# A change to a kernel

A Trainium2 kernel in Tile. Each change is traced through the code before it is run; then its result is given, and at the end why.

## The inputs

From the reference program:

~~~python
D_MODEL = 1024
BATCH = 1
SEQ = 256
DEPTH = 2
D_MIX = D_MODEL
D_FF = 2816
NSA_HEADS = 8
NSA_KV_GROUPS = 2
NSA_HEAD_DIM = 64
NSA_GROUP_SIZE = NSA_HEADS // NSA_KV_GROUPS
NSA_OUT = NSA_HEADS * NSA_HEAD_DIM
NSA_KV_DIM = NSA_KV_GROUPS * NSA_HEAD_DIM
CMP_BLOCK = 32
CMP_STRIDE = 16
SLC_BLOCK = 64
SLC_TOPK = 8
WINDOW = 512
Q_BLOCK = 128
POOL_WINDOWS = (2, 4, 8, 16)
POOL_GROUPS = 4
POOL_GROUP_DIM = 64
POOL_DIM = POOL_GROUPS * POOL_GROUP_DIM
GLA_HEADS = 4
GLA_KEY_DIM = 32
GLA_VAL_DIM = 64
GLA_GATE_RANK = 16
GLA_TAU = 16.0
GLA_CHUNK = 64
GLA_QK = GLA_HEADS * GLA_KEY_DIM
GLA_OUT = GLA_HEADS * GLA_VAL_DIM
IN_SPLITS = (NSA_OUT, NSA_KV_DIM, NSA_KV_DIM, NSA_KV_DIM, NSA_KV_DIM, NSA_KV_DIM, NSA_KV_DIM,
             3 * NSA_HEADS, POOL_DIM, GLA_QK, GLA_QK, GLA_OUT, GLA_GATE_RANK, GLA_OUT)
D_IN = NSA_OUT + 6 * NSA_KV_DIM + 3 * NSA_HEADS + POOL_DIM + 2 * GLA_QK + 2 * GLA_OUT + GLA_GATE_RANK
ALPHA = (2.0 * DEPTH) ** 0.25
LN_EPS = 1e-5
def setup_inputs(seed=0):
    out = dict(first_inputs(seed))
    for name, value in second_inputs(seed + 1).items():
        if name != "x":
            out[name + "_2"] = value
    return out
def setup_inputs(seed=0):
    import zlib
    import numpy as np
    out = dict(_drawn_inputs(seed))
    spreads = {}
    factors = {'gla_ba': 4.08, 'gla_norm_g': 3.192}
    for name, (base, spread) in spreads.items():
        noise = np.random.default_rng([zlib.crc32(name.encode()), seed]).standard_normal(out[name].shape)
        drawn = base * np.exp(spread * noise) if base else spread * noise
        out[name] = __import__('jax').numpy.asarray(drawn.astype(out[name].dtype))
    for name, factor in factors.items():
        out[name] = (out[name] * factor).astype(out[name].dtype)
    return out
~~~

## The kernel

This version passes the check below. Parts that the changes do not touch are left out, as marked.

~~~python
import math
from contextlib import contextmanager
import numpy as np
import concourse.bass as bass
import concourse.tile as tile
from concourse import mybir
from concourse._compat import with_exitstack
F32 = mybir.dt.float32
F32R = mybir.dt.float32r
BF16 = mybir.dt.bfloat16
I32 = mybir.dt.int32
AF = mybir.ActivationFunctionType
ALU = mybir.AluOpType
AX = mybir.AxisListType
PSUM = bass.MemoryType.PSUM
P = 128
T = 256
NT = 2
D = 1024
KD = D // P
HB = 512
ALPHA = 4.0 ** 0.25
LN_EPS = 1e-5
UNIT = 2048
ALL3 = (slice(None),) * 3
POOL_WINDOWS = (2, 4, 8, 16)
NEG = -1e30
LEVELS = (2, 4, 8, 16, 32, 64, 128)
ROPE_THETA = np.float32(500000.0)
RMS_EPS = 1e-6
def host_consts():
    i = np.arange(P)
    tok = np.arange(T)
    parts = {"eye": np.eye(P)}
    parts["causal"] = np.where(i[None, :] <= i[:, None], 0.0, NEG)
    ends = 16 * np.arange(16) + 31
    cmpm = np.where((ends[None, :] <= tok[:, None]) & (np.arange(16)[None, :] < 15), 0.0, NEG)
    parts["cmpm"] = np.concatenate([np.tile(cmpm[t * P:(t + 1) * P], (1, 4)) for t in range(NT)], axis=1)
# ... lines 39 to 69 left out
    parts["last"] = np.tile(i[:, None] == P - 1, (1, P))
# ... lines 71 to 76 left out
    at, pos = 0, {}
    for k, v in parts.items():
        pos[k] = (at, v.shape[1])
        at += v.shape[1]
    return np.concatenate([v.astype(np.float32) for v in parts.values()], axis=1), pos
class Core:
    def __init__(self, ctx, tc, aps):
        self.tc, self.nc, self.a = tc, tc.nc, aps
        pool = lambda name, bufs, **k: ctx.enter_context(tc.tile_pool(name=name, bufs=bufs, **k))
        self.cp = pool("cp", 1)
        self.raw = pool("raw", 2)
        self.wp = pool("wp", 3)
        self.xp = pool("xp", 1)
        self.sp = pool("sp", 4)
        self.pm = pool("pm", 4, space=PSUM)
        nc = self.nc
        self.pos = aps["pos"]
        self.eye = self.const("eye")
        with self.phase("init", 2):
            self.init()
    def init(self):
        nc = self.nc
        self.eyeb = self.cp.tile([P, P], BF16, name="eyeb")
        nc.vector.tensor_copy(self.eyeb, self.eye)
        self.causal = self.cp.tile([P, P], BF16, name="causal")
        self.cmpm = self.cp.tile([P, 2 * 64], BF16, name="cmpm")
        self.glam = self.cp.tile([P, P], I32, name="glam")
# ... lines 104 to 107 left out
        self.chunkm = self.cp.tile([P, P], BF16, name="chunkm")
        nc.vector.tensor_copy(self.chunkm, self.const("chunkm", tmp=True))
        self.after = self.cp.tile([P, 2 * P], BF16, name="after")
        nc.vector.tensor_copy(self.after, self.const("after", tmp=True))
        self.sel = self.cp.tile([24, 8, P], BF16, name="sel")
# ... lines 113 to 115 left out
    def const_ap(self, name):
        at, n = self.pos[name]
        return self.a["consts"][:, at:at + n]
    def const(self, name, tmp=False):
        at, n = self.pos[name]
        t = self.t4([P, n], name) if tmp else self.cp.tile([P, n], F32, name="c_" + name)
        self.nc.sync.dma_start(t, self.a["consts"][:, at:at + n])
        return t
    @contextmanager
    def phase(self, name, t4=0, t2=0, t1=0, npy=4):
        with self.tc.tile_pool(name=name, bufs=1) as p, self.tc.tile_pool(name=name + "_ps", bufs=4, space=PSUM) as ps:
            old = getattr(self, "gp", None), getattr(self, "nt", None), getattr(self, "py", None), getattr(self, "npy", 4)
            self.gp, self.nt, self.py, self.npy = p, (t4, t2, t1), ps, npy
            yield p
            self.gp, self.nt, self.py, self.npy = old
    def t4(self, shape, name, dt=F32):
        return self.gp.tile(shape, dt, tag="t4", name=name, bufs=self.nt[0])
    def t2(self, shape, name, dt=F32):
        return self.gp.tile(shape, dt, tag="t2", name=name, bufs=self.nt[1])
    def t1(self, shape, name, dt=F32):
        return self.gp.tile(shape, dt, tag="t1", name=name, bufs=self.nt[2])
    def s(self, shape, name):
        return self.sp.tile(shape, F32, tag="s", name=name, bufs=36)
    def ps(self, name="pm"):
        return self.pm.tile([P, HB], F32, tag="pm", name=name)
    def psy(self, name="py", tag="py"):
        return self.py.tile([P, HB], F32, tag=tag, name=name, bufs=self.npy if tag == "py" else 4 - self.npy)
    def unit(self, parts, shape):
        nc = self.nc
        n = shape[0] * shape[1]
        raw = self.raw.tile([P, UNIT], F32, name="raw")
        hi = self.wp.tile([P, UNIT], F32R, name="whi")
        lo = self.wp.tile([P, UNIT], F32R, name="wlo")
        v = lambda t: t[:, :n].rearrange("p (a b) -> p a b", a=shape[0])
        for ix, src in parts:
            nc.sync.dma_start(v(raw)[ix], src)
        nc.scalar.activation(hi[:, :n], raw[:, :n], AF.Copy)
        nc.vector.tensor_tensor(lo[:, :n], raw[:, :n], hi[:, :n].bitcast(F32), op=ALU.subtract)
        return v(hi), v(lo)
    def kcols(self, w, c0, n):
        return w[:, c0:c0 + n].rearrange("(k p) c -> p k c", p=P)
    def kunit(self, w, c0, n):
        return self.unit([(ALL3, self.kcols(w, c0, n))], (KD, n))
    def runit(self, w, r0, nr):
        return self.unit([(ALL3, w[r0:r0 + nr * P, :].rearrange("(a p) c -> p a c", p=P))], (nr, D))
    def mm_b(self, out, w, x, c0, n=P):
        nc = self.nc
        (wh, wl), (xh, xl) = w, x
        for k in range(KD):
            for i, (a, b) in enumerate(((wh, xh), (wh, xl), (wl, xh))):
                nc.tensor.matmul(out, a[:, k, c0:c0 + n], b[:, k, :], start=(k == 0 and i == 0),
                                 stop=(k == KD - 1 and i == 2))
    def mm_a(self, out, x, t, w, c0, n):
        nc = self.nc
        (wh, wl), (xh, xl) = w, x
        ts = slice(t * P, (t + 1) * P)
        for k in range(KD):
            for i, (a, b) in enumerate(((xh, wh), (xh, wl), (xl, wh))):
                nc.tensor.matmul(out, a[:, k, ts], b[:, k, c0:c0 + n], start=(k == 0 and i == 0),
                                 stop=(k == KD - 1 and i == 2))
    def split(self, hi, lo, src):
        nc = self.nc
        nc.scalar.activation(hi, src, AF.Copy)
        nc.vector.tensor_tensor(lo, src, hi.bitcast(F32), op=ALU.subtract)
    def new_xT(self):
        return (self.xp.tile([P, KD, T], F32R, name="xTh"), self.xp.tile([P, KD, T], F32R, name="xTl"))
    def to_xT(self, xT, x, t):
        nc = self.nc
        for half in range(2):
            ps = self.psy()
            for j in range(4):
                k = 4 * half + j
                nc.tensor.transpose(ps[:, j * P:(j + 1) * P], x[:, k * P:(k + 1) * P], self.eye)
            s = slice(4 * half, 4 * half + 4)
            ts = slice(t * P, (t + 1) * P)
            self.split(xT[0][:, s, ts], xT[1][:, s, ts], ps.rearrange("p (k t) -> p k t", k=4))
    def rows(self, src, n, name):
        t = self.t4([P, n], name)
        self.nc.sync.dma_start(t, bass.AP(tensor=src.tensor, offset=src.offset, ap=[[0, P], [1, n]]))
        return t
    def rstd(self, var, eps, n=1, scale=1.0):
        nc = self.nc
        t = lambda name: self.s([P, n], name)
        v, y, h, e = t("rv"), t("ry"), t("rh"), t("re")
        nc.vector.tensor_scalar(v, var, scale, eps, op0=ALU.mult, op1=ALU.add)
        nc.vector.tensor_scalar(y.bitcast(I32), v.bitcast(I32), -0.5, float(0x5F3759DF), op0=ALU.mult, op1=ALU.add)
        nc.vector.tensor_scalar(h, v, -0.5, None, op0=ALU.mult)
        for _ in range(3):
            if n == 1:
                nc.vector.scalar_tensor_tensor(e, y, y, h, op0=ALU.mult, op1=ALU.mult)
            else:
                nc.vector.tensor_tensor(e, y, y, op=ALU.mult)
                nc.vector.tensor_tensor(e, e, h, op=ALU.mult)
            nc.vector.scalar_tensor_tensor(y, e, 1.5, y, op0=ALU.add, op1=ALU.mult)
        return y
    def rows_of(self, cols):
        nc = self.nc
        b = self.sp.tile([P, 3, 8], BF16, tag="s", name="parts", bufs=36)
        d = self.s([P, 8], "rest")
        nc.vector.tensor_copy(b[:, 0], cols)
        nc.vector.tensor_tensor(d, cols, b[:, 0], op=ALU.subtract)
        nc.vector.tensor_copy(b[:, 1], d)
        nc.vector.tensor_tensor(d, d, b[:, 1], op=ALU.subtract)
        nc.vector.tensor_copy(b[:, 2], d)
        ps = self.py.tile([24, P], BF16, tag="py", name="pr", bufs=self.npy)
        nc.tensor.transpose(ps, b.rearrange("p a q -> p (a q)"), self.eyeb)
        r = self.sp.tile([24, P], BF16, name="rows", bufs=4)
        nc.vector.tensor_copy(r, ps)
        return r
    def ln(self, x, ys, coef, g, b, xT):
        nc = self.nc
        for t in range(NT):
            v = self.t4([P, D], "lnv")
            st = self.s([P, 2, 6], "st")
            ax = self.t4([P, D], "ax")
            nc.gpsimd.tensor_scalar(ax, x[:, t], ALPHA, None, op0=ALU.mult)
            for h in range(2):
                s = slice(h * HB, (h + 1) * HB)
                nc.vector.scalar_tensor_tensor(v[:, s], ys[t][h], coef, ax[:, s], op0=ALU.mult, op1=ALU.add)
                nc.vector.bn_stats(st[:, h], v[:, s])
            mv = self.s([P, 2], "mv")
            nc.vector.bn_aggr(mv, st)
            r = self.rstd(mv[:, 1:2], LN_EPS)
            nc.vector.tensor_scalar(v, v, mv[:, 0:1], r, op0=ALU.subtract, op1=ALU.mult)
            nc.vector.tensor_tensor(v, v, g, op=ALU.mult)
            nc.vector.tensor_tensor(x[:, t], v, b, op=ALU.add)
            self.to_xT(xT, x[:, t], t)
    def down(self, ys, h, w, first, last):
        nc = self.nc
        (hh, hl), (wh, wl) = h, w
        nj = wh.shape[1]
        for j in range(nj):
            for t in range(NT):
                ts = slice(t * P, (t + 1) * P)
                for i, (a, b) in enumerate(((hh, wh), (hh, wl), (hl, wh))):
                    for q in range(2):
                        nc.tensor.matmul(ys[t][q], a[:, j, ts], b[:, j, q * HB:(q + 1) * HB],
                                         start=(first and j == 0 and i == 0), stop=(last and j == nj - 1 and i == 2))
    def new_ys(self):
        return [[self.ps("ys") for _ in range(2)] for _ in range(NT)]
    def swiglu(self, xT, wg, wu, wd, F):
        nc = self.nc
        nch = F // 256
        ys = self.new_ys()
        pend = None
        for c in range(nch):
            g = self.kunit(wg, c * 256, 256)
            u = self.kunit(wu, c * 256, 256)
            pg = self.psy()
            pu = self.psy()
            for j in range(2):
                self.mm_b(pg[:, j * T:(j + 1) * T], g, xT, j * P)
            for j in range(2):
                self.mm_b(pu[:, j * T:(j + 1) * T], u, xT, j * P)
            s = self.t2([P, HB], "hs")
            nc.scalar.activation(s, pg, AF.Silu)
            nc.vector.tensor_tensor(s, s, pu, op=ALU.mult)
            hh = self.t2([P, HB], "hh", F32R)
            hl = self.t2([P, HB], "hl", F32R)
            self.split(hh, hl, s)
            v = lambda q: q.rearrange("p (j t) -> p j t", j=2)
            if pend:
                self.down(*pend)
            w = self.runit(wd, c * 256, 2)
            pend = (ys, (v(hh), v(hl)), w, c == 0, c == nch - 1)
        self.down(*pend)
        return ys
GQ, GG, GR, DH = 128, 2, 4, 64
def token_mix(c, xT, l):
    with c.phase(f"mix{l}", 6, 14, 16):
        return token_mix_in(c, xT, l)
def token_mix_in(c, xT, l):
    nc, a = c.nc, c.a
    W = a["w_in"][l]
    oh = c.xp.tile([P, KD, T], F32R, name="moh")
    ol = c.xp.tile([P, KD, T], F32R, name="mol")
# ... lines 292 to 300 left out
    pm = c.ps()
# ... lines 302 to 304 left out
    pg = c.ps()
# ... lines 306 to 314 left out
    nc.scalar.activation(ab, ab, AF.Exp, scale=-1.0)
    nc.scalar.activation(ab, ab, AF.Ln, bias=1.0)
# ... lines 317 to 328 left out
    nc.scalar.activation(eb, bc, AF.Exp, scale=1.0 / 16)
    nc.scalar.activation(en, bc, AF.Exp, scale=-1.0 / 16)
# ... lines 331 to 360 left out
    S = [c.t1([P, 256], f"S{n}") for n in range(4)]
# ... lines 362 to 378 left out
        ts = slice(t * P, (t + 1) * P)
        pa = c.ps()
        nc.tensor.matmul(pa, kt[:, ts], qbd[:, t].rearrange("p h i -> p (h i)"), start=True, stop=True)
        at = c.t2([P, 4, P], "at")
# ... lines 383 to 391 left out
        sq = c.t1([P, 256], "sq")
        nc.scalar.activation(sq, po[:, :256], AF.Square)
        ss = c.s([P, 4], "ss")
        nc.vector.tensor_reduce(ss, sq.rearrange("p (h v) -> p h v", h=4), axis=AX.X, op=ALU.add)
        rs = c.rstd(ss, 1e-6, 4, 1.0 / 64)
        on = c.t1([P, 256], "on")
# ... lines 398 to 405 left out
    for half in range(2):
# ... lines 407 to 413 left out
    def kv(name, c0):
        u = c.kunit(W, c0, 256)
        p1 = c.ps()
        c.mm_b(p1[:, :T], u, xT, 0)
        kT[name] = c.t1([P, T], "k" + name)
        nc.scalar.activation(kT[name], p1[:, :T], AF.Copy)
        p2 = c.ps()
        for t in range(NT):
            c.mm_a(p2[:, t * P:(t + 1) * P], xT, t, u, P, P)
        vt[name] = c.t1([P, NT, P], "v" + name)
        nc.vector.tensor_copy(vt[name], p2[:, :T].rearrange("p (t c) -> p t c", t=NT))
    poT = [c.psy("poT") for _ in range(NT)]
    def attend(br, t, name, first):
        k, v = kT[name], vt[name]
        L = (t + 1) * P
        nh = 512 // L
        ts = slice(t * P, (t + 1) * P)
# ... lines 431 to 474 left out
    Z = c.t4([P, 2, 2, T], "Z")
# ... lines 476 to 482 left out
        w1 = c.t4([P, 16, 64], "w1")
        dma(w1, a["cmp_w1"][l, i].rearrange("(j p) h -> p j h", p=P))
        w2 = c.t1([64, 64], "w2")
# ... lines 486 to 517 left out
        ts = slice(t * P, (t + 1) * P)
        pc = c.t1([P, 8, 16], "pc")
        nm = c.s([P, 8], "nmc")
# ... lines 521 to 549 left out
    band_t = c.gp.tile([P, 12 * P], F32, name="band")
# ... lines 551 to 558 left out
    uu = c.kunit(W, 1304, 256)
    pu = c.ps()
# ... lines 561 to 564 left out
    pp = c.ps()
# ... lines 566 to 575 left out
    py = c.ps()
    for j in range(2):
        nc.tensor.matmul(py[:, j * T:(j + 1) * T], pw[:, j, :], pd[:, j, :], start=True, stop=True)
    for j in range(2):
        s = slice(j * T, (j + 1) * T)
        nc.scalar.activation(oh[:, 4 + j], py[:, s], AF.Copy, scale=psc[:, j:j + 1])
        nc.vector.scalar_tensor_tensor(ol[:, 4 + j], py[:, s], psc[:, j:j + 1], oh[:, 4 + j].bitcast(F32), op0=ALU.mult,
                                       op1=ALU.subtract)
    return oh, ol
def nsa_rows(w, j):
    return [((slice(g * 64, g * 64 + 64), slice(None), slice(None)),
             w[g * 256 + 2 * j * 64:g * 256 + 2 * j * 64 + 128, :].rearrange("(r p) c -> p r c", p=64)) for g in range(2)]
def out_proj(c, o, units):
    ys = c.new_ys()
    oh, ol = o
    for i, (b, w) in enumerate(units):
        c.down(ys, (oh[:, b:b + 2], ol[:, b:b + 2]), w(), i == 0, i == len(units) - 1)
    return ys
def rms_in(c, x, g, xT):
    nc = c.nc
    for t in range(NT):
        sq = c.t4([P, D], "sq")
        ss = c.s([P, 1], "ss")
        nc.scalar.activation(sq, x[:, t], AF.Square, accum_out=ss)
        r = c.rstd(ss, RMS_EPS, 1, 1.0 / D)
        nc.vector.scalar_tensor_tensor(sq, x[:, t], r, g, op0=ALU.mult, op1=ALU.mult)
        c.to_xT(xT, sq, t)
def rms_out(c, x, ys, g):
    nc = c.nc
    for t in range(NT):
        sq = c.t4([P, D], "sq")
        s2 = c.s([P, 2], "s2")
        for h in range(2):
            nc.scalar.activation(sq[:, h * HB:(h + 1) * HB], ys[t][h], AF.Square, accum_out=s2[:, h:h + 1])
        ss = c.s([P, 1], "ss")
        nc.vector.tensor_tensor(ss, s2[:, 0:1], s2[:, 1:2], op=ALU.add)
        r = c.rstd(ss, RMS_EPS, 1, 1.0 / D)
        for h in range(2):
            s = slice(h * HB, (h + 1) * HB)
            nc.vector.scalar_tensor_tensor(sq[:, s], ys[t][h], r, g[:, s], op0=ALU.mult, op1=ALU.mult)
        nc.vector.tensor_tensor(x[:, t], x[:, t], sq, op=ALU.add)
def mlp(c, xT, w1, w2):
    nc = c.nc
    nch = 4 * D // 256
    ys = c.new_ys()
    pend = None
    for i in range(nch):
        u = c.kunit(w1, i * 256, 256)
        pu = c.psy()
        for j in range(2):
            c.mm_b(pu[:, j * T:(j + 1) * T], u, xT, j * P)
        s = c.t2([P, HB], "hs")
        nc.scalar.activation(s, pu, AF.Relu)
        nc.vector.tensor_tensor(s, s, s, op=ALU.mult)
        hh = c.t2([P, HB], "hh", F32R)
        hl = c.t2([P, HB], "hl", F32R)
        c.split(hh, hl, s)
        v = lambda q: q.rearrange("p (j t) -> p j t", j=2)
        if pend:
            c.down(*pend)
        pend = (ys, (v(hh), v(hl)), c.runit(w2, i * 256, 2), i == 0, i == nch - 1)
    c.down(*pend)
    return ys
def new_mo(c):
    return (c.xp.tile([P, KD, T], F32R, name="moh"), c.xp.tile([P, KD, T], F32R, name="mol"))
def bcast(c, src, n, name, off=0):
    t = c.t4([P, n], name) if n > 256 else c.t1([P, n], name)
    c.nc.sync.dma_start(t, bass.AP(tensor=src.tensor, offset=src.offset + off, ap=[[0, P], [1, n]]))
    return t
def log1pexp(c, out, ab, n):
    c.nc.scalar.activation(out, ab, AF.Exp, scale=-1.0)
    c.nc.scalar.activation(out, out, AF.Ln, bias=1.0)
def gdn(c, xT, j):
    with c.phase(f"gdn{j}", npy=2) as mp:
        return gdn_in(c, xT, j, mp)
def gdn_in(c, xT, j, mp):
    nc, a = c.nc, c.a
    W = a["gdn_w_in_2"][j]
    oh, ol = new_mo(c)
    dma = nc.sync.dma_start
    def m(shape, name, bufs=1, dt=F32):
        return mp.tile(shape, dt, name=name, bufs=bufs)
# ... lines 658 to 669 left out
    bias = c.s([16, 1], "bias")
    coef = c.s([16, 1], "coef")
# ... lines 672 to 678 left out
    pg = c.ps()
# ... lines 680 to 686 left out
    nc.vector.tensor_scalar(gx, gx, coef, None, op0=ALU.mult)
    nc.vector.tensor_tensor_scan(gx[:8], reset2, gx[:8], 0.0, op0=ALU.mult, op1=ALU.add)
    pg = c.psy()
# ... lines 690 to 703 left out
        ps = c.ps()
# ... lines 705 to 714 left out
    def project(f):
        kq = m([P, 2, 4, T], "kq", 2)
        vT = m([P, 4, T], "vT", 2)
        for i, b0 in ((0, 8), (1, 0)):
            for r in range(2):
                conv_silu(b0 + 4 * f + 2 * r, kq[:, i, 2 * r:2 * r + 2])
        for r in range(2):
            conv_silu(16 + 4 * f + 2 * r, vT[:, 2 * r:2 * r + 2])
        return kq, vT
    def inverse(f, kq):
        hs = slice(4 * f, 4 * f + 4)
# ... lines 726 to 735 left out
        ln = m([P, 2, 8], "ln")
# ... lines 737 to 751 left out
        E = m([P, 8, 2, P], "E", 2)
        rows = [c.rows_of(row[:, i]) for i in range(2)]
# ... lines 754 to 768 left out
        AT = E[:, :, 0, :]
        flat = lambda x: x.rearrange("p m z -> p (m z)")
        both = (0, 1)
        def level(z):
            def one(g):
                ct = m([P, 4, P], "ct", 4)
                nc.gpsimd.tensor_tensor(ct, AT[:, 4 * g:4 * g + 4],
                                        levels[:, None, z * P:(z + 1) * P].to_broadcast([P, 4, P]), op=ALU.mult)
                return ct
            return [one(g) for g in both]
# ... lines 779 to 820 left out
        def flip(x, name):
            o = [m([P, 4, P], name, 2) for g in both]
            for g in both:
                ps = c.psy(tag="pi")
                for q in range(4):
                    nc.tensor.transpose(ps[:, q * P:(q + 1) * P], x[g][:, q, :], c.eye)
                nc.scalar.activation(o[g], mats(ps, 4), AF.Copy)
            return o
# ... lines 829 to 835 left out
    def values(f, kq, vT, xi, E, ex, kst):
# ... lines 837 to 853 left out
        def four(f, evac=None, name=None):
            ps = c.psy()
            for h in range(4):
                f(h, ps[:, h * P:(h + 1) * P])
            if evac is None:
                return mats(ps, 4)
            o = m([P, 4, P], name)
            if evac == "v":
                nc.vector.tensor_copy(o, mats(ps, 4))
            else:
                nc.scalar.activation(o, mats(ps, 4), AF.Copy)
            return o
# ... lines 866 to 868 left out
        S = four(lambda h, o: mm(o, ks[:, h], vn[:, h]), "a", "S")
# ... lines 870 to 889 left out
    def gates(f):
        zs = []
        for p in (2 * f, 2 * f + 1):
            u = c.kunit(W, 3072 + 256 * p, 256)
            ps = c.ps()
            for t in range(NT):
                c.mm_a(ps[:, t * 256:(t + 1) * 256], xT, t, u, 0, 256)
            z = m([P, 4, P], "z", 2)
            nc.scalar.activation(z, mats(ps, 4), AF.Silu)
            nc.gpsimd.tensor_tensor(z, z, ng[:, None, :].to_broadcast([P, 4, P]), op=ALU.mult)
            zs.append(z.rearrange("p (t h) v -> p h t v", t=2))
        return zs
    def finish(f, o1, zs):
        for r in range(2):
            pt = c.psy()
            for h in range(2):
                nc.vector.tensor_tensor(o1[:, 2 * r + h], o1[:, 2 * r + h], zs[r][:, h], op=ALU.mult)
                for t in range(NT):
                    q = h * 2 + t
                    nc.tensor.transpose(pt[:, q * P:(q + 1) * P], o1[:, 2 * r + h, t, :], c.eye)
            b = slice(4 * f + 2 * r, 4 * f + 2 * r + 2)
            c.split(oh[:, b, :], ol[:, b, :], pt.rearrange("p (h t) -> p h t", h=2))
# ... lines 912 to 920 left out
    return oh, ol
def mlstm(c, xT, j):
    with c.phase(f"mlstm{j}", 4, 10, 16):
        return mlstm_in(c, xT, j)
def mlstm_in(c, xT, j):
    nc, a = c.nc, c.a
    W = a["mlstm_w_in_2"][j]
    oh, ol = new_mo(c)
# ... lines 929 to 938 left out
    pm = c.ps()
# ... lines 940 to 950 left out
    F = c.t1([8, T], "F")
    one = c.t1([8, T], "one")
    nc.vector.memset(one, 1.0)
    nc.vector.tensor_tensor_scan(F, one, fr, 0.0, op0=ALU.mult, op1=ALU.add)
# ... lines 955 to 959 left out
    pg = c.ps()
# ... lines 961 to 970 left out
    va = c.gp.tile([P, NT, 8, 132], F32, name="va")
    nc.gpsimd.memset(va[:, :, :, 128:129], 1.0)
    def quad(p):
        qk = c.t4([P, 2, 2, T], "qk")
        for i in range(2):
            u = c.kunit(W, i * 512 + p * 256, 256)
            ps = c.ps()
            for b in range(2):
                c.mm_b(ps[:, b * T:(b + 1) * T], u, xT, b * P)
            nc.scalar.activation(qk[:, i], ps.rearrange("p (b t) -> p b t", b=2), AF.Copy)
        return qk
    def vals(p):
        u = c.kunit(W, 1024 + 256 * p, 256)
        ps = c.ps()
        for t in range(NT):
            c.mm_a(ps[:, t * 256:(t + 1) * 256], xT, t, u, 0, 256)
        for t in range(NT):
            nc.scalar.activation(va[:, t, 2 * p:2 * p + 2, :P], ps[:, t * 256:(t + 1) * 256].rearrange("p (h v) -> p h v", h=2),
                                 AF.Copy)
    def ogate(p):
        u = c.kunit(W, 2048 + 256 * p, 256)
        ps = c.ps()
        for t in range(NT):
            c.mm_a(ps[:, t * 256:(t + 1) * 256], xT, t, u, 0, 256)
        z = c.t2([P, NT, 2, P], "z")
        nc.scalar.activation(z, ps.rearrange("p (t h v) -> p t h v", t=2, h=2), AF.Sigmoid)
        for t in range(NT):
            nc.gpsimd.tensor_tensor(z[:, t], z[:, t], ng[:, p * 256:(p + 1) * 256].rearrange("p (h v) -> p h v", h=2),
                                    op=ALU.mult)
        return z
    def head(h, qk):
        b, rows = (h % 4) // 2, slice((h % 2) * 64, (h % 2) * 64 + 64)
# ... lines 1003 to 1008 left out
        E = c.t2([P, 3, P], "E")
# ... lines 1010 to 1014 left out
        st = c.t2([P, 3, P], "st")
# ... lines 1016 to 1031 left out
        sq = c.t1([P, 2, P], "sqm")
        nc.scalar.activation(sq, ho, AF.Square)
        s2 = c.s([P, 2], "s2m")
        nc.vector.tensor_reduce(s2, sq, axis=AX.X, op=ALU.add)
# ... lines 1036 to 1053 left out
    return oh, ol
def diff(c, xT, j, lambda_init):
    with c.phase(f"diff{j}", 2, 16, 8):
        return diff_in(c, xT, j, lambda_init)
def diff_in(c, xT, j, lambda_init):
    nc, a = c.nc, c.a
    W = a["diff_w_in_2"][j]
    oh, ol = new_mo(c)
# ... lines 1062 to 1073 left out
    nc.vector.tensor_scalar(ngs, ng, 1.0 - lambda_init, None, op0=ALU.mult)
    def rope_T(u, name, scale):
        ps = c.ps()
        for t in range(NT):
# ... lines 1078 to 1099 left out
    for p in range(4):
# ... lines 1101 to 1103 left out
        ps = c.ps()
# ... lines 1105 to 1110 left out
        for t in range(NT):
            L = (t + 1) * P
# ... lines 1113 to 1147 left out
        sq = c.t2([P, 4, P], "dsq")
        nc.scalar.activation(sq, p3, AF.Square)
        s4 = c.s([P, 4], "ds4")
        nc.vector.tensor_reduce(s4, sq, axis=AX.X, op=ALU.add)
        r = c.rstd(s4, RMS_EPS, 4, 1.0 / P)
        o4 = o.rearrange("p h t v -> p (h t) v")
        nc.vector.tensor_tensor(o4, p3, r[:, :, None].to_broadcast([P, 4, P]), op=ALU.mult)
        nc.vector.tensor_tensor(o4, o4, ngs[:, None, :].to_broadcast([P, 4, P]), op=ALU.mult)
        pt = c.ps()
        for m in range(4):
            nc.tensor.transpose(pt[:, m * P:(m + 1) * P], o4[:, m, :], c.eye)
        c.split(oh[:, 2 * p:2 * p + 2, :], ol[:, 2 * p:2 * p + 2, :], pt.rearrange("p (h t) -> p h t", h=2))
    return oh, ol
@with_exitstack
def tile_two_blocks(ctx, tc, aps, out, first=0, last=99):
    nc = tc.nc
    c = Core(ctx, tc, aps)
    x = c.cp.tile([P, NT, D], F32, name="x")
    nc.sync.dma_start(x, aps["x"][0].rearrange("(t p) d -> p t d", p=P))
    xT = c.new_xT()
    with c.phase("first"):
        for t in range(NT):
            c.to_xT(xT, x[:, t], t)
    for l in range(2):
        for s in range(3):
            if not first <= 3 * l + s < last:
                continue
            o = token_mix(c, xT, l) if s == 1 else None
            with c.phase(f"a{l}{s}", 8, 8):
                g = c.rows(aps["ln_g"][l, s], D, "lng")
                b = c.rows(aps["ln_b"][l, s], D, "lnb")
                if s == 1:
                    W = aps["w_out"][l]
                    ys = out_proj(c, o, [(b0, (lambda b0=b0: c.runit(W, b0 * P, 2))) for b0 in (4, 6)] +
                                  [(2 * j, (lambda j=j: c.unit(nsa_rows(W, j), (2, D)))) for j in range(2)])
                    coef = 1.0
                else:
                    i = s // 2
                    ys = c.swiglu(xT, aps["ffn_wg"][l, i], aps["ffn_wu"][l, i], aps["ffn_wd"][l, i], 2816)
                    coef = 0.5
                xT = c.new_xT()
                c.ln(x, ys, coef, g, b, xT)
    ng2 = aps["norm_g_2"]
    for i in range(4):
        kind, j = i % 3, i // 3
        for half in range(2):
            if not first <= 6 + 2 * i + half < last:
                continue
            with c.phase(f"b{i}{half}", 8, 8):
                g0 = c.rows(ng2[i, 2 * half], D, "g0")
                xT = c.new_xT()
                rms_in(c, x, g0, xT)
                g1 = c.rows(ng2[i, 2 * half + 1], D, "g1")
                if half:
                    ys = mlp(c, xT, aps["mlp_w1_2"][i], aps["mlp_w2_2"][i])
                    rms_out(c, x, ys, g1)
            if not half:
                if kind == 0:
                    o, W = gdn(c, xT, j), aps["gdn_w_out_2"][j]
                elif kind == 1:
                    o, W = mlstm(c, xT, j), aps["mlstm_w_out_2"][j]
                else:
                    o, W = diff(c, xT, j, 0.8 - 0.6 * math.exp(-0.3 * i)), aps["diff_w_out_2"][j]
                with c.phase(f"c{i}", 8, 8):
                    g1 = c.rows(ng2[i, 2 * half + 1], D, "g1")
                    ys = out_proj(c, o, [(b, (lambda b=b, W=W: c.runit(W, b * P, 2))) for b in range(0, 8, 2)])
                    rms_out(c, x, ys, g1)
    nc.sync.dma_start(out[0].rearrange("(t p) d -> p t d", p=P), x)
_INS = ["x", "ln_g", "ln_b", "ffn_wg", "ffn_wu", "ffn_wd", "w_in", "w_out", "cmp_pe", "cmp_w1", "cmp_w2", "pool_w",
        "pool_scale", "gla_wa2", "gla_ba", "gla_norm_g", "norm_g_2", "mlp_w1_2", "mlp_w2_2", "gdn_w_in_2", "gdn_conv_2",
        "gdn_a_log_2", "gdn_dt_bias_2", "gdn_norm_g_2", "gdn_w_out_2", "mlstm_w_in_2", "mlstm_gate_b_2",
        "mlstm_norm_g_2", "mlstm_w_out_2", "diff_w_in_2", "diff_lambda_2", "diff_norm_g_2", "diff_w_out_2"]
_OUT = ((1, T, D), "float32")
def kernel(**inputs):
    import concourse.bacc as bacc
    from concourse.bass_utils import run_bass_kernel_spmd
    nc = bacc.Bacc("TRN2", target_bir_lowering=False, num_devices=1)
    consts, pos = host_consts()
    arrays, aps = {}, {"pos": pos}
    for name in _INS + ["consts"]:
        v = np.ascontiguousarray(inputs[name] if name in inputs else consts)
        arrays[f"in_{name}_dram"] = v
        aps[name] = nc.dram_tensor(f"in_{name}_dram", v.shape, mybir.dt.from_np(v.dtype), kind="ExternalInput").ap()
    out = nc.dram_tensor("out_0_dram", _OUT[0], mybir.dt.from_np(np.dtype(_OUT[1])), kind="ExternalOutput").ap()
# ... lines 1232 to 1236 left out
~~~

## The check

Each version is built for the chip and then run in the instruction-level simulator with its race detector on. The run must end, and the outputs must be finite and agree with the reference within bounds. A version can fail by a data race, a semaphore race, a deadlock, NaN or inf, wrong values, a read of memory that it has not written, or a refusal by the build. The simulator fills memory that was never written with NaN and refuses most reads of bytes that still belong to an earlier tile. Tile gives a tile its slot at its first write; tiles of one tag take their slots in the order in which the code first writes them, while other ready work may be reordered; a deadlock over slots is found when the kernel is built. The race detector takes semaphore waits and drains, with what follows from them, as order. Queue order serves between TensorE's matmuls and transposes, except in the row-tile case below; on another engine it does not order a compute instruction's write after an earlier compute instruction's read, whatever the distance. It also counts as data races, when nothing orders them, two engines on one PSUM bank and 32-partition quadrant, reads included; two matmuls from different row tiles of one tiling mode into one bank and quadrant; and two Pool instructions in which different Q7 cores both read or both write the same 16 partitions, the cores being counted from each operand's start partition. A wait on an engine's compute instruction covers its earlier compute instructions. Most reads of SBUF or PSUM bytes last written under another tensor's name are refused, padding included.

## Change 1, to the kernel above

~~~diff
--- before.py
+++ after.py
@@ -22,6 +22,8 @@
 ALPHA = 4.0 ** 0.25
 LN_EPS = 1e-5
 UNIT = 2048
+NA_GLU = 2
+NA_MLP = 3
 ALL3 = (slice(None),) * 3
 POOL_WINDOWS = (2, 4, 8, 16)
 NEG = -1e30
@@ -86,6 +88,7 @@
         self.cp = pool("cp", 1)
         self.raw = pool("raw", 2)
         self.wp = pool("wp", 3)
+        self.wx = None
         self.xp = pool("xp", 1)
         self.sp = pool("sp", 4)
         self.pm = pool("pm", 4, space=PSUM)
@@ -128,6 +131,12 @@
             self.gp, self.nt, self.py, self.npy = p, (t4, t2, t1), ps, npy
             yield p
             self.gp, self.nt, self.py, self.npy = old
+    @contextmanager
+    def more_weights(self, name):
+        with self.tc.tile_pool(name=name, bufs=2) as p:
+            self.wx, self.wn = p, 0
+            yield
+            self.wx = None
     def t4(self, shape, name, dt=F32):
         return self.gp.tile(shape, dt, tag="t4", name=name, bufs=self.nt[0])
     def t2(self, shape, name, dt=F32):
@@ -144,8 +153,12 @@
         nc = self.nc
         n = shape[0] * shape[1]
         raw = self.raw.tile([P, UNIT], F32, name="raw")
-        hi = self.wp.tile([P, UNIT], F32R, name="whi")
-        lo = self.wp.tile([P, UNIT], F32R, name="wlo")
+        wp = self.wp
+        if self.wx is not None:
+            wp = self.wx if self.wn % 5 >= 3 else wp
+            self.wn += 1
+        hi = wp.tile([P, UNIT], F32R, name="whi")
+        lo = wp.tile([P, UNIT], F32R, name="wlo")
         v = lambda t: t[:, :n].rearrange("p (a b) -> p a b", a=shape[0])
         for ix, src in parts:
             nc.sync.dma_start(v(raw)[ix], src)
@@ -222,64 +235,128 @@
         r = self.sp.tile([24, P], BF16, name="rows", bufs=4)
         nc.vector.tensor_copy(r, ps)
         return r
-    def ln(self, x, ys, coef, g, b, xT):
-        nc = self.nc
-        for t in range(NT):
-            v = self.t4([P, D], "lnv")
-            st = self.s([P, 2, 6], "st")
-            ax = self.t4([P, D], "ax")
-            nc.gpsimd.tensor_scalar(ax, x[:, t], ALPHA, None, op0=ALU.mult)
-            for h in range(2):
-                s = slice(h * HB, (h + 1) * HB)
-                nc.vector.scalar_tensor_tensor(v[:, s], ys[t][h], coef, ax[:, s], op0=ALU.mult, op1=ALU.add)
-                nc.vector.bn_stats(st[:, h], v[:, s])
-            mv = self.s([P, 2], "mv")
-            nc.vector.bn_aggr(mv, st)
-            r = self.rstd(mv[:, 1:2], LN_EPS)
-            nc.vector.tensor_scalar(v, v, mv[:, 0:1], r, op0=ALU.subtract, op1=ALU.mult)
-            nc.vector.tensor_tensor(v, v, g, op=ALU.mult)
-            nc.vector.tensor_tensor(x[:, t], v, b, op=ALU.add)
-            self.to_xT(xT, x[:, t], t)
-    def down(self, ys, h, w, first, last):
+    def ln(self, x, t, ys, coef, g, b):
+        nc = self.nc
+        v = self.gp.tile([P, D], F32, name="lnv", bufs=2)
+        ax = self.gp.tile([P, D], F32, name="ax", bufs=2)
+        st = self.s([P, 2, 6], "st")
+        nc.gpsimd.tensor_scalar(ax, x[:, t], ALPHA, None, op0=ALU.mult)
+        for h in range(2):
+            s = slice(h * HB, (h + 1) * HB)
+            nc.vector.scalar_tensor_tensor(v[:, s], ys[t][h], coef, ax[:, s], op0=ALU.mult, op1=ALU.add)
+            nc.vector.bn_stats(st[:, h], v[:, s])
+        mv = self.s([P, 2], "mv")
+        nc.vector.bn_aggr(mv, st)
+        nm = self.s([P, 1], "nm")
+        nc.scalar.activation(nm, mv[:, 0:1], AF.Copy, scale=-1.0)
+        for h in range(2):
+            s = slice(h * HB, (h + 1) * HB)
+            nc.scalar.activation(v[:, s], v[:, s], AF.Identity, bias=nm)
+        r = self.rstd(mv[:, 1:2], LN_EPS)
+        for h in range(2):
+            s = slice(h * HB, (h + 1) * HB)
+            nc.vector.scalar_tensor_tensor(v[:, s], v[:, s], r, g[:, s], op0=ALU.mult, op1=ALU.mult)
+            nc.vector.tensor_tensor(x[:, t, s], v[:, s], b[:, s], op=ALU.add)
+    def rms_out(self, x, t, ys, g):
+        nc = self.nc
+        sq = self.gp.tile([P, D], F32, name="sq", bufs=2)
+        s2 = self.s([P, 2], "s2")
+        for h in range(2):
+            nc.scalar.activation(sq[:, h * HB:(h + 1) * HB], ys[t][h], AF.Square, accum_out=s2[:, h:h + 1])
+        ss = self.s([P, 1], "ss")
+        nc.vector.tensor_tensor(ss, s2[:, 0:1], s2[:, 1:2], op=ALU.add)
+        r = self.rstd(ss, RMS_EPS, 1, 1.0 / D)
+        for h in range(2):
+            s = slice(h * HB, (h + 1) * HB)
+            nc.vector.scalar_tensor_tensor(sq[:, s], ys[t][h], r, g[:, s], op0=ALU.mult, op1=ALU.mult)
+            nc.vector.tensor_tensor(x[:, t, s], x[:, t, s], sq[:, s], op=ALU.add)
+    def rms_in(self, x, t, g, xT):
+        nc = self.nc
+        sq = self.gp.tile([P, D], F32, name="sq", bufs=2)
+        s2 = self.s([P, 2], "s2")
+        for h in range(2):
+            s = slice(h * HB, (h + 1) * HB)
+            nc.scalar.activation(sq[:, s], x[:, t, s], AF.Square, accum_out=s2[:, h:h + 1])
+        ss = self.s([P, 1], "ss")
+        nc.vector.tensor_tensor(ss, s2[:, 0:1], s2[:, 1:2], op=ALU.add)
+        r = self.rstd(ss, RMS_EPS, 1, 1.0 / D)
+        for h in range(2):
+            s = slice(h * HB, (h + 1) * HB)
+            nc.vector.scalar_tensor_tensor(sq[:, s], x[:, t, s], r, g[:, s], op0=ALU.mult, op1=ALU.mult)
+        self.to_xT(xT, sq, t)
+    def down_j(self, ys, h, w, j, t, first, last):
         nc = self.nc
         (hh, hl), (wh, wl) = h, w
-        nj = wh.shape[1]
-        for j in range(nj):
-            for t in range(NT):
-                ts = slice(t * P, (t + 1) * P)
-                for i, (a, b) in enumerate(((hh, wh), (hh, wl), (hl, wh))):
-                    for q in range(2):
-                        nc.tensor.matmul(ys[t][q], a[:, j, ts], b[:, j, q * HB:(q + 1) * HB],
-                                         start=(first and j == 0 and i == 0), stop=(last and j == nj - 1 and i == 2))
+        ts = slice(t * P, (t + 1) * P)
+        for i, (a, b) in enumerate(((hh, wh), (hh, wl), (hl, wh))):
+            for q in range(2):
+                nc.tensor.matmul(ys[t][q], a[:, j, ts], b[:, j, q * HB:(q + 1) * HB], start=(first and i == 0),
+                                 stop=(last and i == 2))
+    def downs(self, ys, units, first, last, tiles=(0, 1)):
+        for t in tiles:
+            for i, (h, w) in enumerate(units):
+                nj = w[0].shape[1]
+                for j in range(nj):
+                    self.down_j(ys, h, w, j, t, first and i == 0 and j == 0, last and i == len(units) - 1 and j == nj - 1)
     def new_ys(self):
         return [[self.ps("ys") for _ in range(2)] for _ in range(NT)]
-    def swiglu(self, xT, wg, wu, wd, F):
-        nc = self.nc
-        nch = F // 256
-        ys = self.new_ys()
-        pend = None
+    def h_tiles(self):
+        f = lambda name: self.gp.tile([P, HB], F32R, name=name, bufs=5)
+        return f("hh"), f("hl")
+    def tok_to_feat(self, s):
+        ps = self.psy()
+        for j in range(2):
+            for t in range(NT):
+                m = j * 2 + t
+                self.nc.tensor.transpose(ps[:, m * P:(m + 1) * P], s[:, t * 256 + j * P:t * 256 + (j + 1) * P], self.eye)
+        return ps
+    def ffn(self, nch, na, up, wd, post):
+        nd = 3
+        v = lambda q: q.rearrange("p (j t) -> p j t", j=2)
+        ys, pend, started = None, [], False
         for c in range(nch):
-            g = self.kunit(wg, c * 256, 256)
-            u = self.kunit(wu, c * 256, 256)
-            pg = self.psy()
-            pu = self.psy()
+            s = up(c, c < na)
+            hh, hl = self.h_tiles()
+            self.split(hh, hl, self.tok_to_feat(s) if c < na else s)
+            if len(pend) == 1 and c <= nch - nd:
+                ys = ys or self.new_ys()
+                self.downs(ys, pend, not started, False)
+                pend, started = [], True
+            pend.append(((v(hh), v(hl)), self.runit(wd, c * 256, 2)))
+        for t in range(NT):
+            self.downs(ys, pend, False, True, (t,))
+            post(t, ys)
+    def products(self, u, xT, a, ps):
+        if a:
+            for t in range(NT):
+                self.mm_a(ps[:, t * 256:(t + 1) * 256], xT, t, u, 0, 256)
+        else:
             for j in range(2):
-                self.mm_b(pg[:, j * T:(j + 1) * T], g, xT, j * P)
-            for j in range(2):
-                self.mm_b(pu[:, j * T:(j + 1) * T], u, xT, j * P)
-            s = self.t2([P, HB], "hs")
-            nc.scalar.activation(s, pg, AF.Silu)
-            nc.vector.tensor_tensor(s, s, pu, op=ALU.mult)
-            hh = self.t2([P, HB], "hh", F32R)
-            hl = self.t2([P, HB], "hl", F32R)
-            self.split(hh, hl, s)
-            v = lambda q: q.rearrange("p (j t) -> p j t", j=2)
-            if pend:
-                self.down(*pend)
-            w = self.runit(wd, c * 256, 2)
-            pend = (ys, (v(hh), v(hl)), w, c == 0, c == nch - 1)
-        self.down(*pend)
-        return ys
+                self.mm_b(ps[:, j * T:(j + 1) * T], u, xT, j * P)
+    def swiglu(self, xT, wg, wu, wd, F, post):
+        nc = self.nc
+        def up(c, a):
+            pp = []
+            for w in (wg, wu):
+                u = self.kunit(w, c * 256, 256)
+                pp.append(self.ps() if a else self.psy())
+                self.products(u, xT, a, pp[-1])
+            s = self.gp.tile([P, HB], F32, name="hs", bufs=3)
+            nc.scalar.activation(s, pp[0], AF.Silu)
+            nc.vector.tensor_tensor(s, s, pp[1], op=ALU.mult)
+            return s
+        self.ffn(F // 256, NA_GLU, up, wd, post)
+    def mlp(self, xT, w1, w2, post):
+        nc = self.nc
+        def up(c, a):
+            u = self.kunit(w1, c * 256, 256)
+            ps = self.ps() if a else self.psy()
+            self.products(u, xT, a, ps)
+            s = self.gp.tile([P, HB], F32, name="hs", bufs=3)
+            nc.scalar.activation(s, ps, AF.Relu)
+            nc.vector.tensor_tensor(s, s, s, op=ALU.mult)
+            return s
+        self.ffn(4 * D // 256, NA_MLP, up, w2, post)
 GQ, GG, GR, DH = 128, 2, 4, 64
 def token_mix(c, xT, l):
     with c.phase(f"mix{l}", 6, 14, 16):
@@ -585,57 +662,13 @@
 def nsa_rows(w, j):
     return [((slice(g * 64, g * 64 + 64), slice(None), slice(None)),
              w[g * 256 + 2 * j * 64:g * 256 + 2 * j * 64 + 128, :].rearrange("(r p) c -> p r c", p=64)) for g in range(2)]
-def out_proj(c, o, units):
+def out_proj(c, o, units, post):
     ys = c.new_ys()
     oh, ol = o
-    for i, (b, w) in enumerate(units):
-        c.down(ys, (oh[:, b:b + 2], ol[:, b:b + 2]), w(), i == 0, i == len(units) - 1)
-    return ys
-def rms_in(c, x, g, xT):
-    nc = c.nc
+    uu = [((oh[:, b:b + 2], ol[:, b:b + 2]), w()) for b, w in units]
     for t in range(NT):
-        sq = c.t4([P, D], "sq")
-        ss = c.s([P, 1], "ss")
-        nc.scalar.activation(sq, x[:, t], AF.Square, accum_out=ss)
-        r = c.rstd(ss, RMS_EPS, 1, 1.0 / D)
-        nc.vector.scalar_tensor_tensor(sq, x[:, t], r, g, op0=ALU.mult, op1=ALU.mult)
-        c.to_xT(xT, sq, t)
-def rms_out(c, x, ys, g):
-    nc = c.nc
-    for t in range(NT):
-        sq = c.t4([P, D], "sq")
-        s2 = c.s([P, 2], "s2")
-        for h in range(2):
-            nc.scalar.activation(sq[:, h * HB:(h + 1) * HB], ys[t][h], AF.Square, accum_out=s2[:, h:h + 1])
-        ss = c.s([P, 1], "ss")
-        nc.vector.tensor_tensor(ss, s2[:, 0:1], s2[:, 1:2], op=ALU.add)
-        r = c.rstd(ss, RMS_EPS, 1, 1.0 / D)
-        for h in range(2):
-            s = slice(h * HB, (h + 1) * HB)
-            nc.vector.scalar_tensor_tensor(sq[:, s], ys[t][h], r, g[:, s], op0=ALU.mult, op1=ALU.mult)
-        nc.vector.tensor_tensor(x[:, t], x[:, t], sq, op=ALU.add)
-def mlp(c, xT, w1, w2):
-    nc = c.nc
-    nch = 4 * D // 256
-    ys = c.new_ys()
-    pend = None
-    for i in range(nch):
-        u = c.kunit(w1, i * 256, 256)
-        pu = c.psy()
-        for j in range(2):
-            c.mm_b(pu[:, j * T:(j + 1) * T], u, xT, j * P)
-        s = c.t2([P, HB], "hs")
-        nc.scalar.activation(s, pu, AF.Relu)
-        nc.vector.tensor_tensor(s, s, s, op=ALU.mult)
-        hh = c.t2([P, HB], "hh", F32R)
-        hl = c.t2([P, HB], "hl", F32R)
-        c.split(hh, hl, s)
-        v = lambda q: q.rearrange("p (j t) -> p j t", j=2)
-        if pend:
-            c.down(*pend)
-        pend = (ys, (v(hh), v(hl)), c.runit(w2, i * 256, 2), i == 0, i == nch - 1)
-    c.down(*pend)
-    return ys
+        c.downs(ys, uu, True, True, (t,))
+        post(t, ys)
 def new_mo(c):
     return (c.xp.tile([P, KD, T], F32R, name="moh"), c.xp.tile([P, KD, T], F32R, name="mol"))
 def bcast(c, src, n, name, off=0):
@@ -1158,61 +1191,72 @@
             nc.tensor.transpose(pt[:, m * P:(m + 1) * P], o4[:, m, :], c.eye)
         c.split(oh[:, 2 * p:2 * p + 2, :], ol[:, 2 * p:2 * p + 2, :], pt.rearrange("p (h t) -> p h t", h=2))
     return oh, ol
+def sublayers(aps):
+    first = [("ffn", l, 0) if s == 0 else ("ffn", l, 1) if s == 2 else ("mix", l, 0) for l in range(2) for s in range(3)]
+    second = [k for i in range(4) for k in ((("gdn", "mlstm", "diff")[i % 3], i, i // 3), ("mlp", i, 0))]
+    return first + second
 @with_exitstack
 def tile_two_blocks(ctx, tc, aps, out, first=0, last=99):
     nc = tc.nc
     c = Core(ctx, tc, aps)
     x = c.cp.tile([P, NT, D], F32, name="x")
-    nc.sync.dma_start(x, aps["x"][0].rearrange("(t p) d -> p t d", p=P))
+    for t in range(NT):
+        nc.sync.dma_start(x[:, t], aps["x"][0, t * P:(t + 1) * P, :])
+    subs = list(enumerate(sublayers(aps)))[first:last]
+    ng2 = aps["norm_g_2"]
+    def gains(n):
+        r = []
+        if n < 6:
+            r = [c.rows(aps[k][n // 3, n % 3], D, k) for k in ("ln_g", "ln_b")]
+        else:
+            r = [c.rows(ng2[(n - 6) // 2, 2 * (n % 2) + 1], D, "g1")]
+        if n + 1 >= 6 and n + 1 < 14:
+            r.append(c.rows(ng2[(n - 5) // 2, 2 * ((n + 1) % 2)], D, "g0"))
+        return r
+    def ender(n, g, xT):
+        def post(t, ys):
+            if n < 6:
+                c.ln(x, t, ys, 1.0 if n % 3 == 1 else 0.5, g[0], g[1])
+            else:
+                c.rms_out(x, t, ys, g[0])
+            if n == subs[-1][0]:
+                nc.sync.dma_start(out[0, t * P:(t + 1) * P, :], x[:, t])
+            elif n + 1 < 6:
+                c.to_xT(xT, x[:, t], t)
+            else:
+                c.rms_in(x, t, g[-1], xT)
+        return post
     xT = c.new_xT()
-    with c.phase("first"):
+    with c.phase("first", 2):
         for t in range(NT):
-            c.to_xT(xT, x[:, t], t)
-    for l in range(2):
-        for s in range(3):
-            if not first <= 3 * l + s < last:
-                continue
-            o = token_mix(c, xT, l) if s == 1 else None
-            with c.phase(f"a{l}{s}", 8, 8):
-                g = c.rows(aps["ln_g"][l, s], D, "lng")
-                b = c.rows(aps["ln_b"][l, s], D, "lnb")
-                if s == 1:
-                    W = aps["w_out"][l]
-                    ys = out_proj(c, o, [(b0, (lambda b0=b0: c.runit(W, b0 * P, 2))) for b0 in (4, 6)] +
-                                  [(2 * j, (lambda j=j: c.unit(nsa_rows(W, j), (2, D)))) for j in range(2)])
-                    coef = 1.0
-                else:
-                    i = s // 2
-                    ys = c.swiglu(xT, aps["ffn_wg"][l, i], aps["ffn_wu"][l, i], aps["ffn_wd"][l, i], 2816)
-                    coef = 0.5
-                xT = c.new_xT()
-                c.ln(x, ys, coef, g, b, xT)
-    ng2 = aps["norm_g_2"]
-    for i in range(4):
-        kind, j = i % 3, i // 3
-        for half in range(2):
-            if not first <= 6 + 2 * i + half < last:
-                continue
-            with c.phase(f"b{i}{half}", 8, 8):
-                g0 = c.rows(ng2[i, 2 * half], D, "g0")
-                xT = c.new_xT()
-                rms_in(c, x, g0, xT)
-                g1 = c.rows(ng2[i, 2 * half + 1], D, "g1")
-                if half:
-                    ys = mlp(c, xT, aps["mlp_w1_2"][i], aps["mlp_w2_2"][i])
-                    rms_out(c, x, ys, g1)
-            if not half:
-                if kind == 0:
-                    o, W = gdn(c, xT, j), aps["gdn_w_out_2"][j]
-                elif kind == 1:
-                    o, W = mlstm(c, xT, j), aps["mlstm_w_out_2"][j]
-                else:
-                    o, W = diff(c, xT, j, 0.8 - 0.6 * math.exp(-0.3 * i)), aps["diff_w_out_2"][j]
-                with c.phase(f"c{i}", 8, 8):
-                    g1 = c.rows(ng2[i, 2 * half + 1], D, "g1")
-                    ys = out_proj(c, o, [(b, (lambda b=b, W=W: c.runit(W, b * P, 2))) for b in range(0, 8, 2)])
-                    rms_out(c, x, ys, g1)
-    nc.sync.dma_start(out[0].rearrange("(t p) d -> p t d", p=P), x)
+            if first < 6:
+                c.to_xT(xT, x[:, t], t)
+            else:
+                c.rms_in(x, t, c.rows(ng2[(first - 6) // 2, 2 * (first % 2)], D, "g0"), xT)
+    for n, (kind, l, j) in subs:
+        o = None
+        if kind == "mix":
+            o = token_mix(c, xT, l)
+            W = aps["w_out"][l]
+            units = [(b, (lambda b=b: c.runit(W, b * P, 2))) for b in (4, 6)]
+            units += [(2 * i, (lambda i=i: c.unit(nsa_rows(W, i), (2, D)))) for i in range(2)]
+        elif kind in ("gdn", "mlstm", "diff"):
+            if kind == "diff":
+                o, W = diff(c, xT, j, 0.8 - 0.6 * math.exp(-0.3 * l)), aps["diff_w_out_2"][j]
+            else:
+                o, W = (gdn if kind == "gdn" else mlstm)(c, xT, j), aps[kind + "_w_out_2"][j]
+            units = [(b, (lambda b=b: c.runit(W, b * P, 2))) for b in range(0, 8, 2)]
+        with c.phase(f"p{n}", 3), c.more_weights(f"w{n}"):
+            g = gains(n)
+            xn = c.new_xT()
+            post = ender(n, g, xn)
+            if o is not None:
+                out_proj(c, o, units, post)
+            elif kind == "ffn":
+                c.swiglu(xT, aps["ffn_wg"][l, j], aps["ffn_wu"][l, j], aps["ffn_wd"][l, j], 2816, post)
+            else:
+                c.mlp(xT, aps["mlp_w1_2"][l], aps["mlp_w2_2"][l], post)
+            xT = xn
 _INS = ["x", "ln_g", "ln_b", "ffn_wg", "ffn_wu", "ffn_wd", "w_in", "w_out", "cmp_pe", "cmp_w1", "cmp_w2", "pool_w",
         "pool_scale", "gla_wa2", "gla_ba", "gla_norm_g", "norm_g_2", "mlp_w1_2", "mlp_w2_2", "gdn_w_in_2", "gdn_conv_2",
         "gdn_a_log_2", "gdn_dt_bias_2", "gdn_norm_g_2", "gdn_w_out_2", "mlstm_w_in_2", "mlstm_gate_b_2",
~~~

### Trace

1. The hunks in order.
- Constants: `NA_GLU = 2`, `NA_MLP = 3`.
- `self.wx` and `more_weights`: a second weight pool, 2 slots for each of `whi`, `wlo`. `unit` selects a pool by `self.wn % 5`.
- `ln`, `rms_out`, `rms_in` become per-`t` methods with tags `lnv`, `ax`, `sq`, 2 buffers each.
- `down_j`/`downs`: the token tile becomes the outer loop.
- `h_tiles`: `hh`, `hl`, 5 buffers. `tok_to_feat`: four transposes into a `py` bank.
- `ffn`: delayed creation of `ys`, and a `pend` list of up to 3 units.
- `products`, `swiglu`, `mlp`: the first `na` chunks take `self.ps()` (tag `pm`), the others `self.psy()` (tag `py`).
- `out_proj`: all four weight units are loaded first, then one `t` at a time.
- `tile_two_blocks`: one list of 14 sublayers, with `post` called per `t`.

2. Weight slots. For `out_proj`, `wn` is 0, 1, 2, 3: three units in `wp`, one in `wx`. All four are live and 3 + 2 slots hold them. In `swiglu` the down unit of chunk c is number 3c+2. The last three held are 26, 29, 32, with mod 5 equal to 1, 4, 2. `wp` receives 26, 27, 30, 31, 32. Units 27, 30 and 31 are released by their own up products, so one held slot leaves two to circulate. `wx` receives 28 and 29. In `mlp` the held units are 27, 29, 31, mod 5 equal to 2, 4, 1: two in `wp`, one in `wx`. Unit 30 (mod 0) takes `wp`'s third slot and unit 31 follows once unit 30's products or earlier ones release. No cycle here.

3. Does the new `xn = c.new_xT()` need a slot that `xT` still holds, with `xp` at one buffer? The first write of `xn` is in `post`, through `to_xT`. Every read of `xT` comes earlier, in `up` or in the mixer, and none of those reads depends on `post`. Closed by the slot being given at first write.

4. Layout of a token-major chunk. `mm_a` writes `ps[:, t * 256:(t + 1) * 256]`, so column t·256 + f. `tok_to_feat` reads `s[:, t * 256 + j * P:...]` and writes block m = 2j + t. The view `"p (j t) -> p j t"` with j=2 gives 256 tokens for each j, namely blocks 2j and 2j+1. This matches `a[:, j, ts]` in `down_j`.

5. Accumulation flags. `start` is true only when `first and i == 0 and j == 0` at unit 0, for each `ys[t][q]`, each being a whole bank. In `ffn` the first call passes `not started` = True, later ones False. The final call passes last=True for `(t,)`. In `out_proj` each `t` has True, True. Each bank holds one group; the Trainium skill's PSUM page wants `first_mm` on a group's first matmul only, and that holds.

6. Norm arithmetic. `nm` = −mean through Copy with scale −1, Identity adds it as bias, then `v·r·g` and `+ b`. This equals the old (v − mean)·r·g + b. `rms_in` sums two halves of squares, same statistic. The operands are fp32 in SBUF or one PSUM input, legal for Scalar and Vector.

7. SBUF at the fullest feed-forward phase, n=5, which has `lnv`, `ax` and `sq`. Phase tiles: `t4` 3×4096, `lnv` 8192, `ax` 8192, `sq` 8192, `hh`+`hl` 20480, `hs` 6144: 63488. `wx` 32768. `raw` 16384, `wp` 49152, `xp` 32768, `x` 8192. Sum 202752. Small constants: eye 512, eyeb 256, causal 256, cmpm 256, glam 512, chunkm 256, after 512, sel 2048: 4608. `sp`: 36 small slots at about 64 bytes plus 1024: 3328. Total about 210688, against about 208 KiB. It fits by about 2 KiB on the printed tiles; init and some `s` tiles are partly left out, so this is not fully closed.

8. PSUM slots in `swiglu`. `pm` has 4 slots, `py` has 4. Chunk 0 takes two `pm` tiles, chunk 1 two more. At c=1, `len(pend) == 1 and c <= nch - nd` (1 ≤ 8) holds, so `ys = ys or self.new_ys()` makes four `pm` tiles, first written by `downs`. The four earlier tiles are released once each `s` is computed. At c=2, `c < na` is 2 < 2, false, and `psy()` is used from then on. `pm` is never requested again while `ys` lives. Closed for `NA_GLU = 2`.

9. The same question for `mlp`, with `NA_MLP = 3` and nch = 16.
- c=0: one `pm` tile for `ps`; `pend` gets unit 0.
- c=1: one `pm` tile; the test is 1 == 1 and 1 ≤ 13, so `new_ys()` runs and `downs` writes `ys[0][0]`, `ys[0][1]`, `ys[1][0]`, `ys[1][1]`. All four `pm` slots now belong to `ys`, after the two up tiles are released.
- c=2: `up(c, c < na)` has 2 < 3, true, so `ps = self.ps() if a else self.psy()` asks for another `pm` tile, and `mm_a` is its first write.

10. Can a `ys` tile be freed before that? Its last accesses are the final `downs(..., (t,))` and `post(t, ys)` after the loop. Those follow accumulation of every chunk, chunk 2 included, whose `hh`/`hl` come from `s`, from the very `ps` tile that lacks a slot. Can the chunk-2 tile be served ahead of `ys`? No: tiles of one tag are first written in code order, and the `ys` writes precede it. Can `ys` use other banks? `new_ys` calls `self.ps("ys")`, also tag `pm`, with 4 buffers; the phase pool holds the other four of the 8 banks. The wait is circular: the chunk-2 tile waits for a `ys` release, and the release waits for chunk 2.

11. Reach: `sublayers` contains ("mlp", i, 0) at n=7, 9, 11 and 13, and `first=0, last=99` keeps them all. No data-dependent path avoids it. The `out_proj` phases use only four `pm` tiles for `ys`, with `psy` for the transposes, so they close.

12. Weighing. The slot cycle in `mlp` at c=2 holds on every schedule and is found while the kernel is built, before any simulated access could race or give a wrong value. The space total is the only rival, and its visible sum fits. The forecast is a deadlock over the `pm` slots.

Verdict before the run: it deadlocks (chance of passing: 3 in 100).

### Result

The version deadlocked.

~~~text
DeadlockException: Deadlock detected!
Tile pm_12798 (needed by I-12799, InstMatmult from kernel.py::187) is waiting for a slot of tag 'pm' (without tag= or offset=, a tile's tag is its name) of pool 'pm' (bufs=4); all of that tag's slots are held by ys_12758, ys_12759, ys_12760, ys_12761.
Tile whi_13068 (needed by I-13071, InstActivation from kernel.py::165) is waiting for a slot of tag 'whi' (without tag= or offset=, a tile's tag is its name) of pool 'w7' (bufs=2); all of that tag's slots are held by whi_12793, whi_12982.
Tile raw_13159 (needed by I-13162, InstDMACopy from kernel.py::164) is waiting for a slot of tag 'raw' (without tag= or offset=, a tile's tag is its name) of pool 'raw' (bufs=2); all of that tag's slots are held by raw_13067, raw_13073.
Tile whi_13074 (needed by I-13077, InstActivation from kernel.py::165) is waiting for a slot of tag 'whi' (without tag= or offset=, a tile's tag is its name) of pool 'wp' (bufs=3); all of that tag's slots are held by whi_12884, whi_12890, whi_12976.
If the tiles on a line above must be live at the same time, raise bufs= for their tag or give some of them another tag.
  line 1276, in kernel: with tile.TileContext(nc) as tc:
~~~

## Trying a fix

Steps 9 and 10 found it: `pm_12798` is the chunk-2 tile, and `ys_12758` to `ys_12761` hold all four `pm` slots. The `w7`, `wp` and `raw` lines queue behind it. `NA_MLP = 3` set it off; the repair here stops `pm` requests once `ys` lives.

~~~diff
--- before.py
+++ after.py
@@ -24,5 +24,5 @@
 UNIT = 2048
 NA_GLU = 2
-NA_MLP = 3
+NA_MLP = 2
 ALL3 = (slice(None),) * 3
 POOL_WINDOWS = (2, 4, 8, 16)
~~~

Chunks 0 and 1 take one `pm` tile each before `ys`, and chunk 2 onwards takes `py`, so nothing asks for `pm` while `ys` lives. The token-major start, the delayed `ys` and the per-token ending stay. Unit numbers and held weights do not change, nor does the SBUF total. The remaining risk is a fault in the later phases or in the simulated run that the build's deadlock hid; the traced layout, flags and norms speak against one. Chance of passing: 89 in 100.

The patched version passed the check.

The run confirms that with `NA_MLP = 2` the build ends and all 14 sublayers pass the simulated check; the patched version was not run on a chip. The patch cures the cycle and adds no explicit dependency; chunk 2's up tile now takes its turn among the `py` slots. It gives up the third token-major chunk of each `mlp`. The test in `ffn` still ignores `na`, so raising `NA_MLP` or `NA_GLU` to 3 would again request `pm` while `ys` lives.

## Why change 1 failed

A slot is held until its tile's last access, so no tile of a tag may be needed for the accumulators' own completion once they fill that tag. The four slots come from `pool("pm", 4, space=PSUM)`; the release rule is how Tile works, not something the message states. Before the change `mlp` and `swiglu` took every up product from `psy()`, so only `ys` used `pm` there.

On a chip. The build stops while the instructions are being ordered, so no program exists and nothing reaches a chip.

The trace in hindsight. Steps 9 and 10 decided it, and they hold. Recounted: `nch` is 16, the bound is 13, and `mlp` sits at n=7, 9, 11 and 13. The down units held at the end are 26, 29, 32 in `swiglu` and 27, 29, 31 in `mlp`. Step 7's sum of 210688 bytes, against about 208 KiB, rested partly on left-out lines and guessed small slots. The patched version keeps the same pools and buffer counts and passes, so the kernel fits, though the exact sum stays unproven. The same pass supports steps 2 and 3 on the weight and `xn` slots.

To carry over. When early loop trips borrow the PSUM tag of long-lived accumulators that fill all its slots, compare for every caller the trip that first writes the accumulators with the last trip that borrows. One constant may be safe (2) while the next (3) closes a cycle.
